# A change to a kernel

A Trainium2 kernel in Tile for eight cores. Each change is traced through the code before it is run; then its result is given, and at the end why.

## The inputs

From the reference program:

~~~python
D_MODEL = 1024
BATCH = 1
SEQ = 1024
DEPTH = 1
HEAD_DIM = 64
H_HGRN = 4
H_GLA = 6
H_RWKV = 6
W_HGRN = H_HGRN * HEAD_DIM
W_GLA = H_GLA * HEAD_DIM
W_RWKV = H_RWKV * HEAD_DIM
MIX_WIDTH = W_HGRN + W_GLA + W_RWKV
GLA_GATE_RANK = 16
GLA_GATE_NORMALIZER = 16.0
RWKV_DECAY_RANK = 64
RWKV_ICLR_RANK = 64
RWKV_GATE_RANK = 128
RWKV_GN_EPS = 64e-5
N_HGRN_COLS = 4 * W_HGRN
N_GLA_COLS = 4 * W_GLA + GLA_GATE_RANK
N_RWKV_COLS = 3 * W_RWKV + RWKV_DECAY_RANK + RWKV_ICLR_RANK + RWKV_GATE_RANK
N_IN = N_HGRN_COLS + N_GLA_COLS + N_RWKV_COLS
RWKV_SPLITS = [W_RWKV, 2 * W_RWKV, 3 * W_RWKV, 3 * W_RWKV + RWKV_DECAY_RANK,
               3 * W_RWKV + RWKV_DECAY_RANK + RWKV_ICLR_RANK]
D_FF = 4 * D_MODEL
CHUNK = 64
LN_EPS = 1e-5
RMS_EPS = 1e-5
F_MIN = 1e-30
DEEPNORM_ALPHA = (2.0 * DEPTH) ** 0.25
DEEPNORM_BETA = (8.0 * DEPTH) ** -0.25
kernel_name = "hybrid_hgrn2_gla_rwkv7_deepnorm_adaln"
_first_inputs = setup_float32
_narrow_inputs = setup_float32
~~~

The reference program's inputs, by name, type and shape, before any split over the cores:

~~~text
x: bfloat16 [1, 1024, 1024]
c: bfloat16 [1, 1024]
hgrn_lb_logits: bfloat16 [1, 256]
ada_w: bfloat16 [1, 1024, 6144]
ada_b: bfloat16 [1, 6144]
w_in: bfloat16 [1, 1024, 3984]
hgrn_norm_g: bfloat16 [1, 256]
gla_alpha_up: bfloat16 [1, 16, 384]
gla_alpha_b: bfloat16 [1, 384]
gla_norm_g: bfloat16 [1, 384]
rwkv_mu: bfloat16 [1, 1408]
rwkv_w0: bfloat16 [1, 384]
rwkv_w_up: bfloat16 [1, 64, 384]
rwkv_a0: bfloat16 [1, 384]
rwkv_a_up: bfloat16 [1, 64, 384]
rwkv_g_up: bfloat16 [1, 128, 384]
rwkv_k_k: bfloat16 [1, 384]
rwkv_k_a: bfloat16 [1, 384]
rwkv_r_k: bfloat16 [1, 6, 64]
rwkv_gn_g: bfloat16 [1, 384]
rwkv_gn_b: bfloat16 [1, 384]
w_out: bfloat16 [1, 1024, 1024]
ln1_g: bfloat16 [1, 1024]
ln1_b: bfloat16 [1, 1024]
mlp_w_up: bfloat16 [1, 1024, 4096]
mlp_w_down: bfloat16 [1, 4096, 1024]
ln2_g: bfloat16 [1, 1024]
ln2_b: bfloat16 [1, 1024]
~~~

## The kernel

This version passes the check below. Parts that the changes do not touch are left out, as marked.

~~~python
import contextlib
import numpy as np
import ml_dtypes
import concourse.bass as bass
from concourse import mybir
from concourse.libnrt import PhysicalAddress, get_dma_mask_from_physical, logical_to_physical_core_id
from concourse.kernels.custom_comms.mesh import tile_mesh_allgather_device
F32 = mybir.dt.float32
BF = mybir.dt.bfloat16
A = mybir.AluOpType
AF = mybir.ActivationFunctionType
AX = mybir.AxisListType
G8 = [list(range(8))]
ALPHA = 2.0 ** 0.25
P = 128
def input_shard_spec():
    return {}
def _level_mask(h):
    s = np.arange(P)[:, None]
    t = np.arange(P)[None, :]
    return ((s // h) % 2 == 0) & ((t // h) % 2 == 1) & (s // (2 * h) == t // (2 * h))
def _diag_mask(g):
    s = np.arange(P)[:, None]
    t = np.arange(P)[None, :]
    return (s // g == t // g) & (s <= t)
def _consts():
# ... lines 27 to 33 left out
    on = np.ones((64, 64))
# ... lines 35 to 41 left out
    tbl = np.zeros((8, P, 10), np.float32)
    for pid in range(8):
        tbl[pid, :, 0:8] = (np.arange(8) < pid)[None, :]
        tbl[pid, :, 8] = float(pid > 0)
        if pid > 0:
            tbl[pid, pid - 1, 9] = 1.0
    return f.astype(ml_dtypes.bfloat16), r.astype(ml_dtypes.bfloat16), tbl
NSLOT = 9
MH = 2 * P + 7 * 64
MG = MH + 4 * 64
MC = MG + 2 * 64
NMK = MC + P
LNEXP = "natural_log_exp_and_others"
def kernel(tc, ins, outs):
    nc = tc.nc
    V, S, PE, PL = nc.vector, nc.scalar, nc.tensor, nc.gpsimd
# ... lines 58 to 61 left out
    tbl_d = nc.inline_tensor(tblnp, name="ctbl")
    pid = nc.partition_id()
    st = contextlib.ExitStack()
    cp = st.enter_context(tc.sbuf_pool(name="cp", bufs=1))
    wp = st.enter_context(tc.sbuf_pool(name="wp", bufs=NSLOT))
    ps = st.enter_context(tc.psum_pool(name="ps", bufs=1))
    acc = st.enter_context(tc.psum_pool(name="acc", bufs=1))
    mixs = contextlib.ExitStack()
    mp = mixs.enter_context(tc.sbuf_pool(name="mp", bufs=1))
    def T(pool, shape, dt, name, tag=None, bufs=None):
        kw = {}
        if tag is not None:
            kw["tag"] = tag
        if bufs is not None:
            kw["bufs"] = bufs
        return pool.tile(shape, dt, name=name, **kw)
    def F3(name, shape=None, g=""):
        return T(mp, shape or [P, 3, P], F32, name, "f384" + g, 3)
    def B3(name, shape=None, g=""):
        return T(mp, shape or [P, 3, P], BF, name, "b384" + g, 2)
    def PS(shape, name, dt=F32, g=False):
        return ps.tile(shape, dt, name=name, tag="psg" if g else "psr", bufs=2 if g else 4)
    def after(later, *earlier):
        for e in earlier:
            tc.add_manual_dep(later.ins, e.ins.name, mybir.DependencyInfo(mybir.DependencyClass.NoSync, mybir.DependencyReason.SCHED_ONLY), reason="table order")
    fl = lambda t: t.rearrange("p a b -> p (a b)")
    def dep(later, earlier):
        tc.add_manual_dep(later.ins, earlier.ins.name, mybir.DependencyInfo(mybir.DependencyClass.Sync, mybir.DependencyReason.DATA), reason="dma order")
    def warm_pe(n, src, w=512):
        t = ps.tile([P, 512], F32, name="pwm", tag="psr", bufs=4)
        for _ in range(n):
            PE.matmul(t[:, 0:w], ident, src, start=True, stop=True)
    sync = nc.sync
    wdmas = []
    def wslot(name):
        return wp.tile([P, 4096], BF, name=name, tag="w")
    def wdma(o, i, after=None):
        d = sync.dma_start(out=o, in_=i)
        if len(wdmas) >= 2:
            dep(d, wdmas[-2])
        if after is not None:
            dep(d, after)
        wdmas.append(d)
        return d
    def load_cols(w, c0, n, name, after=None):
        t = wslot(name)
        v = t[:, 0:8 * n].rearrange("p (k n) -> p k n", k=8)
        wdma(v, w[:, c0:c0 + n].rearrange("(k p) n -> p k n", p=P), after)
        return v
    w_in = ins["w_in"][0]
    crow = T(mp, [8, P], BF, "crow")
    cst = T(cp, [P, 2 * P], BF, "cst")
    xt = T(cp, [P, 1024], BF, "xt")
    xlast = T(mp, [8, 1024], BF, "xlast")
    tbl = T(cp, [P, 10], F32, "tbl")
    prow = T(mp, [36, P], BF, "prow")
    prow2 = T(mp, [48, P], BF, "prow2")
    lw_ = T(mp, [65, 384], BF, "lw_")
    la_ = T(mp, [65, 384], BF, "la_")
    aup = T(mp, [17, 384], BF, "aup")
    gup = T(mp, [P, 384], BF, "gup")
    mk = T(mp, [P, NMK], BF, "mk")
    warm = T(cp, [P, 1], F32, "warm")
    lnb = T(cp, [P, 1], F32, "lnb")
    zr = T(cp, [1, 640], BF, "zr")
    V.memset(warm[:], 0.0)
    V.memset(lnb[:], float(10 * np.log(2.0)))
    V.memset(zr[:], 0.0)
    S.activation(warm[:], warm[:], AF.Tanh)
    sync.dma_start(out=crow[:], in_=ins["c"][0].rearrange("(b p) -> b p", p=P))
    sync.dma_start(out=cst[:], in_=cf_d[:])
    ada1 = wslot("ada1")[:, 0:2048].rearrange("p (k n) -> p k n", k=8)
    nc.scalar.dma_start(out=ada1, in_=ins["ada_w"][0, :, bass.ds(pid * 256, 256)].rearrange("(k p) n -> p k n", p=P))
    sync.dma_start(out=xt[:], in_=ins["x"][0, bass.ds(pid * P, P), :])
    RB = 2576
    sync.dma_start(out=prow2[:], in_=ins["ada_b"][0].rearrange("(b p) -> b p", p=P))
    sync.dma_start(out=xlast[:], in_=ins["x"][0].rearrange("(c q) d -> c q d", q=P)[:, P - 1, :])
    sync.dma_start(out=tbl[:], in_=tbl_d[bass.ds(pid, 1)].rearrange("a p c -> (a p) c"))
    w_hx = load_cols(w_in, RB + 1152, 256, "w_hx")
    rows = [("rwkv_mu", 0, 11), ("rwkv_k_k", 11, 3), ("rwkv_k_a", 14, 3), ("rwkv_r_k", 17, 3),
            ("ln1_g", 20, 8), ("ln1_b", 28, 8)]
    for nm, r0, n in rows:
        src = ins[nm][0]
        if nm == "rwkv_r_k":
            src = src.flatten()
        sync.dma_start(out=prow[r0:r0 + n, :], in_=src.rearrange("(b p) -> b p", p=P))
    ident = cst[:, 0:P]
    bones = cst[:, P:2 * P]
    Ut = T(mp, [P, 7, 6, P], BF, "Ut", "big")
    PL.memset(Ut[:, 0:4], 0.0)
    pc_ = PS([P, 8], "pc_", BF)
# ... lines 153 to 155 left out
    cth = T(mp, [P, 8], F32, "cth")
    S.activation(cth[:], cf32[:], AF.Tanh, scale=0.5)
    cact0 = T(mp, [P, 8], F32, "cact0")
    V.scalar_tensor_tensor(cact0[:], cth[:], 1.0, cf32[:], A.add, A.mult)
    cact = T(cp, [P, 8], BF, "cact")
    V.tensor_scalar(cact[:], cact0[:], 0.5, None, A.mult)
    pm1 = PS([P, 2], "pm1")
    for j in range(2):
        for k in range(8):
            PE.matmul(pm1[:, j:j + 1], ada1[:, k, j * P:(j + 1) * P], cact[:, k:k + 1], start=(k == 0), stop=(k == 7))
    m1 = T(cp, [P, 2], F32, "m1")
    m1c = V.tensor_copy(m1[:], pm1[:])
    m1all = T(cp, [P, 8, 2], F32, "m1all")
    tile_mesh_allgather_device(tc, m1all[:], m1[:], "R p f -> S p R f", replica_groups=G8)
    w_k = load_cols(w_in, RB + 384, 384, "w_k", m1c)
    sync.dma_start(out=lw_[0:64, :], in_=ins["rwkv_w_up"][0])
    sync.dma_start(out=lw_[64:65, :], in_=ins["rwkv_w0"][0:1, :])
    sync.dma_start(out=la_[0:64, :], in_=ins["rwkv_a_up"][0])
    sync.dma_start(out=la_[64:65, :], in_=ins["rwkv_a0"][0:1, :])
    w_r = load_cols(w_in, RB, 384, "w_r")
    w_v = load_cols(w_in, RB + 768, 384, "w_v")
    sync.dma_start(out=gup[:], in_=ins["rwkv_g_up"][0])
    sync.dma_start(out=aup[0:16, :], in_=ins["gla_alpha_up"][0])
    sync.dma_start(out=aup[16:17, :], in_=ins["gla_alpha_b"][0:1, :])
    wdma(mk[:], cr_d[:])
    w_gr = load_cols(w_in, 1024 + 1152, 400, "w_gr")
    w_hi = load_cols(w_in, 512, 512, "w_hi")
    w_hq = load_cols(w_in, 0, 512, "w_hq")
    bcp = T(cp, [P, 1408], BF, "bcp")
    boff = {}
    o0 = 0
    for nm in ("hgrn_norm_g", "gla_norm_g", "rwkv_gn_g", "rwkv_gn_b"):
        n = ins[nm].shape[-1]
        boff[nm] = bcp[:, o0:o0 + n]
        sync.dma_start(out=boff[nm], in_=ins[nm][0:1, :].to_broadcast([P, n]))
        o0 += n
    w_gk = load_cols(w_in, 1024 + 384, 384, "w_gk")
    w_gv = load_cols(w_in, 1024 + 768, 384, "w_gv")
    ada2 = wslot("ada2")[:].rearrange("p (k n) -> p k n", k=8)
    wdma(ada2, ins["ada_w"][0, :, bass.ds(pid * 512 + 2048, 512)].rearrange("(k p) n -> p k n", p=P))
    w_gq = load_cols(w_in, 1024, 384, "w_gq")
    wo = [load_cols(ins["w_out"][0], n * 512, 512, "w_o") for n in range(2)]
    PL.memset(Ut[:, 4:7], 0.0)
    Sb = T(mp, [P, 3, P], BF, "Sb")
    PL.memset(Sb[:], 0.0)
    Sw = T(mp, [P, 5, P], BF, "Sw")
    PL.memset(Sw[:], 0.0)
    rst = T(cp, [P, 3, P], F32, "rst")
    PL.memset(rst[:], 1.0)
    PL.memset(rst[:, :, 0:1], 0.0)
    th = T(mp, [65, P], BF, "th")
    PL.memset(th[64:65, :], 1.0)
# ... lines 208 to 211 left out
    X = T(mp, [P, 6, P], BF, "X")
    XT = T(mp, [P, 6, P], BF, "XT")
# ... lines 214 to 217 left out
    PE.transpose(pp2[:], prow2[:], ident[0:48, 0:48])
    adab = T(cp, [P, 48], F32, "adab")
    V.tensor_copy(adab[:], pp2[:])
    pp = PS([P, 36], "pp", BF)
    PE.transpose(pp[:], prow[:], ident[0:36, 0:36])
    prm = T(cp, [P, 36], F32, "prm")
    V.tensor_copy(prm[:], pp[:])
    mu = prm[:, 0:11]
    omu = T(cp, [P, 11], F32, "omu")
    V.tensor_scalar(omu[:], mu, -1.0, 1.0, A.mult, A.add)
    omka = T(cp, [P, 3], F32, "omka")
    V.tensor_scalar(omka[:], prm[:, 14:17], -1.0, 1.0, A.mult, A.add)
    px = [PS([P, 4, P], "px", BF), PS([P, 4, P], "px", BF)]
    for k in range(8):
        PE.transpose(px[k % 2][:, k // 2, :], xt[:, k * P:(k + 1) * P], ident)
    sel = T(mp, [8, 1], BF, "sel")
    V.tensor_copy(sel[:], tbl[0:8, 9:10])
    ph = PS([P, 8], "ph")
    for k in range(8):
        PE.matmul(ph[:, k:k + 1], xlast[:, k * P:(k + 1) * P], sel[:], start=True, stop=True)
    warm_pe(8, Ut[:, 0, 0:4, :])
    mod = T(cp, [P, 48], F32, "mod")
    V.tensor_tensor(mod[:, 0:16], m1all[:].rearrange("p a b -> p (a b)"), adab[:, 0:16], A.add)
    s1p = T(cp, [P, 8], F32, "s1p")
    V.tensor_scalar(s1p[:], mod[:, 8:16], 1.0, None, A.add)
    sh1 = mod[:, 0:8]
# ... lines 244 to 250 left out
    for k in range(8):
        o_, i_ = hT(k)[:, 1:129], px[k % 2][:, k // 2, :]
        if k % 2:
            S.activation(o_, i_, AF.Identity, scale=s1p[:, k:k + 1], bias=sh1[:, k:k + 1])
        else:
            V.tensor_scalar(o_, i_, s1p[:, k:k + 1], sh1[:, k:k + 1], A.mult, A.add)
    def zero_bank(dst):
        n = dst.shape[-1]
        PE.matmul(dst, zr[:, 512:640], zr[:, 0:n], start=True, stop=False, skip_group_check=True)
    oa = [acc.tile([P, 512], F32, name="oa%d" % i) for i in range(2)]
    zero_bank(oa[0][:])
    zero_bank(oa[1][:])
    def oacc(head, lhsT, rhs, w=64):
        c0 = head * 64
        b, o = divmod(c0, 512)
        assert o + w <= 512
        PE.matmul(oa[b][:, o:o + w], lhsT, rhs, start=False, stop=False, skip_group_check=True)
    def zfm(w, c0, n, name, halo):
        nb = n // P
        q = 129 if halo else P
        t = PS([P, 3 if halo else 4, q], name, g=not halo)
        for b in range(nb):
            for k in range(8):
                PE.matmul(t[:, b, :], w[:, k, c0 + b * P:c0 + (b + 1) * P], hT(k)[:, 129 - q:129], start=(k == 0), stop=(k == 7))
        return t
    def ztm(w, c0, n, name):
        t = PS([P, 512], name, g=True)
        for k in range(8):
            PE.matmul(t[:, 0:n], hT(k)[:, 1:129], w[:, k, c0:c0 + n], start=(k == 0), stop=(k == 7))
        return t
    sh = {}
    def shift_mix(z, nb, r0, name, tag):
        t1 = T(mp, [P, 3, P], F32, name + "_t", "smt", 2)
        o = T(mp, [P, nb, P], BF, name, tag)
        for b in range(nb):
            S.activation(t1[:, b, :], z[:, b, 1:129], AF.Copy, scale=omu[:, r0 + b:r0 + b + 1])
        for b in range(nb):
            V.scalar_tensor_tensor(o[:, b, :], z[:, b, 0:128], mu[:, r0 + b:r0 + b + 1], t1[:, b, :], A.mult, A.add)
        return o
    def rwkv():
# ... lines 291 to 323 left out
        DC = 0.5 * float(np.exp(-0.5))
# ... lines 325 to 347 left out
        AR = T(mp, [P, 3, 2, P], BF, "AR")
# ... lines 349 to 383 left out
        tb = T(mp, [P, 3, P], BF, "tb")
        after(PL.tensor_tensor(tb[:], rm[:], kn[:], A.mult), bke)
        for b in range(3):
            PL.tensor_scalar(tb[:, b, :], tb[:, b, :], prm[:, 17 + b:18 + b], None, A.mult)
# ... lines 388 to 390 left out
        ZA = T(mp, [P, 6, P], BF, "ZA")
        vt = T(mp, [P, 6, 64], BF, "vt")
        BKt = T(mp, [P, 2, 384], BF, "BKt")
        def half(t, l, odd):
            return t.rearrange("p a (c two w) -> p a c two w", two=2, w=1 << l)[:, :, :, odd, :]
        def tm_copies():
            pt1 = PS([P, 3, P], "pt1", BF)
            pvc = PS([P, 3, P], "pvc")
            for b in range(3):
                PE.transpose(pt1[:, b, :], ARs[:, b, 0, :], ident)
                PE.matmul(pvc[:, b, :], vm[:, b, :], mk[:, MC:MC + P], start=True, stop=True)
            S.copy(ZA[:, :, 64:128], pt1[:].rearrange("p a (h k) -> p (a h) k", h=2))
            S.copy(vt[:].rearrange("p h k -> p (h k)"), fl(pvc[:]))
        def tm_copies2():
            pt2 = PS([P, 6, P], "pt2", BF)
            for b in range(3):
                PE.transpose(pt2[:, b, :], BKe[:, 0, b, :], ident)
                PE.transpose(pt2[:, 3 + b, :], BKe[:, 1, b, :], ident)
            S.copy(BKt[:].rearrange("p a b -> p (a b)"), fl(pt2[:]))
            pz = PS([P, 6, 64], "pz")
            for h in range(6):
                PE.matmul(pz[:, h, :], Gm[:, h, 256:384], vt[:, h, :], start=True, stop=True)
            S.copy(ZA[:, :, 0:64], pz[:])
        for l in range(0, 7):
# ... lines 415 to 417 left out
            for g in range(2):
# ... lines 419 to 435 left out
                V.tensor_tensor(xo, xo, cw(pxt[:]), A.add)
                yield
            if l == 2:
                tm_copies()
# ... lines 440 to 449 left out
        XR = T(mp, [P, 3, 2, 64], BF, "XR")
# ... lines 451 to 464 left out
        tile_mesh_allgather_device(tc, XRall[:], XR[:].rearrange("p a c b -> p (a c b)"), "R p f -> S p R f", replica_groups=G8, stream="r")
        yield
        pq = PS([P, 3, P], "pq")
        PE.matmul(pq[:], ident, ARs[:, :, 1, :], start=True, stop=False, skip_group_check=True)
        for h in range(6):
            b, r = h // 2, 64 * (h % 2)
            PE.matmul(pq[r:r + 64, b, :], Wt[:, h, :], Gm[:, h, 128:256], start=False, stop=False, skip_group_check=True)
        Qt = T(mp, [P, 3, P], BF, "Qt")
        S.copy(Qt[:], pq[:])
        sh["Qt"] = Qt
        for h in range(6):
            oacc(10 + h, Gm[:, h, 384:512], vt[:, h, :])
            oacc(10 + h, Gm[:, h, 128:256], SA0[:, h, :])
        yield
        def bonus():
            pbn = PS([P, 6], "pbn")
            for b in range(3):
                PE.matmul(pbn[:, 2 * b:2 * b + 2], tb[:, b, :], bones[:, 0:P:64], start=True, stop=True)
            bon = T(mp, [P, 6], F32, "bon")
            V.tensor_copy(bon[:], pbn[:])
            pgt = PS([P, 384], "pgt")
            PE.matmul(pgt[:], sgb[:], gup[:], start=True, stop=True)
            gtt = B3("gtt", [P, 384])
            S.copy(gtt[:], pgt[:])
            gadd = T(mp, [P, 384], BF, "gadd")
            pbv = PS([P, 3, P], "pbv", BF)
            for b in range(3):
                PE.transpose(pbv[:, b, :], vm[:, b, :], ident)
            V.tensor_tensor(gadd[:].rearrange("p (h k) -> p h k", h=6), pbv[:].rearrange("p a (h k) -> p (a h) k", h=2), bon[:].unsqueeze(2).to_broadcast([P, 6, 64]), A.mult)
            V.tensor_tensor(gadd[:], gadd[:], boff["rwkv_gn_b"], A.add)
            V.tensor_tensor(gadd[:], gadd[:], gtt[:], A.mult)
            V.tensor_tensor(gmr[:, 640:1024], boff["rwkv_gn_g"], gtt[:], A.mult)
            sh["gadd"] = gadd
        sh["bonus"] = bonus
        xr = XRall[:].rearrange("p c (a t b) -> p c a t b", a=3, t=2)
        sh["gate"] = S.copy(Sall[:, 1], xr[:, 0, :, 1, :])
        for c in range(1, 7):
            for r in (0, 64):
                psn = PS([P, 3, 64], "psn")
                PE.matmul(psn[r:r + 64], ident[r:r + 64, r:r + 64], xr[r:r + 64, c, :, 1, :], start=True, stop=False, skip_group_check=True)
                for b in range(3):
                    PE.matmul(psn[r:r + 64, b, :], xr[r:r + 64, c, b, 0, :], Sall[r:r + 64, c, b, :], start=False, stop=False, skip_group_check=True)
                S.copy(Sall[r:r + 64, c + 1], psn[r:r + 64])
            if c < 4:
                warm_pe(6, xt[:, 0:P], P)
            yield
    def rwkv_fin():
        for r in (0, 64):
            (V.tensor_copy if r == 0 else S.copy)(Sb[r:r + 64, :, r:r + 64], Sall[r:r + 64, bass.ds(pid, 1), :, :].rearrange("p o a b -> p (o a) b"))
        for b in range(3):
            oacc(10 + 2 * b, sh["Qt"][:, b, :], Sb[:, b, :], w=P)
    Sall = T(mp, [P, 8, 3, 64], BF, "Sall")
    PL.memset(Sall[:, 0], 0.0)
    XG = T(mp, [P, 330], BF, "XG")
    bend = T(mp, [P, 5], F32, "bend")
    gmr = T(mp, [P, 1024], BF, "gmr")
    qins = {}
    def logsig(src, n, name):
        au = F3(name + "_a", [P, n, P], "g")
        S.activation(au[:], src, AF.Abs)
        S.activation(au[:], au[:], AF.Exp, scale=-1.0)
        after(S.activation(au[:], au[:], AF.Ln, bias=1.0), sh["pl3"])
        V.scalar_tensor_tensor(fl(au[:]), fl(src), 0.0, fl(au[:]), A.min, A.subtract)
        return au
    def gla(name, n, q, k, lg, ls, vtok, head0, pair0, levels, g, m0):
        A_ = lambda i: ("A%d" % i) if name == "g" else None
        nl = len(levels)
        b = T(mp, [P, n, P], F32, name + "_b", "B1" if name == "g" else "B2")
        V.tensor_tensor_scan(fl(b[:]), fl(rst[:, 0:n, :]), fl(lg[:]), 0.0, A.mult, A.add)
        V.tensor_scalar(bend[:, pair0:pair0 + n], b[:, :, 127], ls, None, A.mult)
        Ei = T(mp, [P, n, 2, P], BF, name + "_Ei")
        for p_ in range(n):
            S.activation(Ei[:, p_, 1, :], b[:, p_, :], AF.Exp, scale=-ls, bias=bend[:, pair0 + p_:pair0 + p_ + 1])
        ke = T(mp, [P, n, P], BF, name + "_ke", A_(4))
        V.tensor_tensor(ke[:], k[:], Ei[:, :, 1, :], A.mult)
        yield
        pk = PS([P, n, P], name + "_pk", BF, g=True)
        for p_ in range(n):
# ... lines 543 to 550 left out
        V.tensor_copy(xg[64:128, pair0:pair0 + n, :], pu[64:128, :, 64:128])
        yield
        D = T(mp, [P, nl + 1, n, P], F32, name + "_D", "gD")
        bv = b[:].rearrange("p a (c w) -> p (a c) w", w=g)
# ... lines 555 to 562 left out
        E = T(mp, [P, nl + 2, n, P], BF, name + "_E", "gE")
        S.activation(E[:, 0:nl + 1], D[:], AF.Exp, scale=ls)
        S.activation(E[:, nl + 1], D[:, 0], AF.Exp, scale=-ls)
        yield
        S.activation(Ei[:, :, 0, :], b[:], AF.Exp, scale=ls)
        qin = T(mp, [P, n, P], BF, name + "_qin", A_(5))
        PL.tensor_tensor(qin[:], q[:], Ei[:, :, 0, :], A.mult)
# ... lines 570 to 572 left out
        f4 = lambda t: t.rearrange("p a b c -> p a (b c)")
        V.tensor_tensor(f4(qh[:]), f4(E[:, 0:nl + 1]), fl(q[:]).unsqueeze(1).to_broadcast([P, nl + 1, n * P]), A.mult)
        PL.tensor_tensor(f4(kh[:]), f4(E[:, 1:nl + 2]), fl(k[:]).unsqueeze(1).to_broadcast([P, nl + 1, n * P]), A.mult)
        yield
        inner = [(0, nl)] + [(li, li - 1) for li in range(2, nl + 1)]
        ni = len(inner)
        sm = T(mp, [P, n, 2, ni + 1, 64], BF, name + "_sm")
        mv = mk[:, m0:m0 + (ni + 1) * 64].rearrange("p (i t) -> p i t", i=ni + 1)
        for p_ in range(n):
            for r in range(2):
# ... lines 583 to 589 left out
                V.tensor_tensor(sm[:, p_, r], pc[:], mv, A.mult)
            yield
            if p_ > 0:
                av(p_ - 1, sm, ni, head0, vtok)
        av(n - 1, sm, ni, head0, vtok)
        yield
    def av(p_, sm, ni, head0, vtok):
        def part(s0, s1, t0, i):
            PE.matmul(oa[b][t0:t0 + 64, o:o + 64], sm[s0:s1, p_, r, i, :], vtok[s0:s1, hd * 64:hd * 64 + 64], start=False, stop=False, skip_group_check=True)
        for r in range(2):
            hd = 2 * p_ + r
            b, o = divmod((head0 + hd) * 64, 512)
            for i in range(ni):
                part(0, 64, 0, i)
                if i:
                    part(64, 128, 64, i)
            part(0, 128, 64, ni)
    def silu_gate(t, z, n, normg, dst, name):
        t2 = B3(name + "_t2", [P, n], g="g")
        V.scalar_tensor_tensor(t2[:], t, 1.0, z, A.add, A.mult)
        PL.tensor_scalar(dst, t2[:], 0.5, None, A.mult)
        PL.tensor_tensor(dst, dst, normg, A.mult)
    def glah():
# ... lines 613 to 618 left out
        S.copy(hal[0:16, :], pha[:])
        yield
        zh_i = ztm(w_hi, 0, 512, "zh_i")
        hv = T(mp, [P, 256], BF, "hv", "A9")
        S.copy(hv[:], zh_i[:, 0:256])
        yield
        pl2 = S.preload_act_table_set("exp_and_others")
        after(pl2, sh["ln1"])
        sgl_t = F3("sgl_t", [P, 384], g="g")
        t1_ = S.activation(sgl_t[:], zg_r[:, 0:384], AF.Tanh, scale=0.5)
        shg_t = F3("shg_t", [P, 256], g="g")
        t2_ = S.activation(shg_t[:], zh_i[:, 256:512], AF.Tanh, scale=0.5)
        silu_gate(sgl_t[:], zg_r[:, 0:384], 384, boff["gla_norm_g"], gmr[:, 256:640], "sgl")
        silu_gate(shg_t[:], zh_i[:, 256:512], 256, boff["hgrn_norm_g"], gmr[:, 0:256], "shg")
        zh_q = zfm(w_hq, 0, 512, "zh_q", False)
        tq = F3("tq", [P, 2, P], g="g")
        t3_ = S.activation(tq[:], zh_q[:, 0:2, :], AF.Tanh, scale=0.5)
        pl3 = S.preload_act_table_set(LNEXP)
        for t_ in (t1_, t2_, t3_):
            after(t_, pl2)
            after(pl3, t_)
        sh["pl3"] = pl3
        yield
        hq = T(mp, [P, 2, P], BF, "hq", "A7")
        hq0 = B3("hq0", [P, 2, P], g="g")
        V.scalar_tensor_tensor(fl(hq0[:]), fl(tq[:]), 1.0, fl(zh_q[:, 0:2, :]), A.add, A.mult)
        PL.tensor_scalar(hq[:], hq0[:], 0.5 * 0.125, None, A.mult)
        hlog = logsig(zh_q[:, 2:4, :], 2, "hl")
        hkx = F3("hkx", [P, 2, P], g="g")
        V.tensor_tensor(hkx[:], hlog[:], zh_q[:, 2:4, :], A.subtract)
        hk = T(mp, [P, 2, P], BF, "hk", "A8")
        S.activation(hk[:], hkx[:], AF.Exp)
        V.tensor_scalar(hlog[:], hlog[:], float(np.log(1e-30)), None, A.max)
        yield
        pal = PS([P, 3, P], "pal", g=True)
        for b in range(3):
            PE.matmul(pal[:, b, :], aup[:, b * P:(b + 1) * P], hal[:], start=True, stop=True)
        glog = logsig(pal[:], 3, "gl")
        yield
        zg_k = zfm(w_gk, 0, 384, "zg_k", False)
        gk = T(mp, [P, 3, P], BF, "gk", "A1")
        S.copy(gk[:], zg_k[:, 0:3, :])
        yield
        zg_v = ztm(w_gv, 0, 384, "zg_v")
        gv = T(mp, [P, 384], BF, "gv", "A3")
        S.copy(gv[:], zg_v[:, 0:384])
        yield
        gq = T(mp, [P, 3, P], BF, "gq", "A2")
        gh = gla("h", 2, hq, hk, hlog, 1.0, hv, 0, 3, [64, 32, 16], 16, MH)
        gg = gla("g", 3, gq, gk, glog, 1.0 / 16.0, gv, 4, 0, [64], 64, MG)
        for g_ in (gh, gg, gh, gg):
            next(g_)
            yield
        V.tensor_copy(XG[:, 320:325], bend[:])
        V.tensor_tensor(XG[:, 325:330], bend[:], XG[:, 320:325], A.subtract)
        XGall = T(mp, [P, 8, 330], BF, "XGall")
        tile_mesh_allgather_device(tc, XGall[:], XG[:], "R p f -> S p R f", replica_groups=G8, stream="g")
        sh["XGall"] = XGall
        yield "sent"
        zg_q = zfm(w_gq, 0, 384, "zg_q", False)
        S.mul(gq[:], zg_q[:, 0:3, :], 0.125)
        yield
        for g_ in (gh, gh, gg, gg):
            next(g_)
            yield
        sh["gh"], sh["gg"] = gh, gg
    def coefs():
        XGall = sh["XGall"]
        cm = tbl[:, 0:8]
        lp = T(mp, [P, 5, 8], F32, "lp")
        V.tensor_tensor(lp[:], XGall[:, :, 320:325].rearrange("p c a -> p a c"), XGall[:, :, 325:330].rearrange("p c a -> p a c"), A.add)
        V.tensor_tensor(lp[:], lp[:], cm.unsqueeze(1).to_broadcast([P, 5, 8]), A.mult)
        rst8 = T(cp, [P, 5, 8], F32, "rst8")
        V.memset(rst8[:], 1.0)
        V.memset(rst8[:, :, 0:1], 0.0)
        ic = T(mp, [P, 5, 8], F32, "ic")
        V.tensor_tensor_scan(fl(ic[:]), fl(rst8[:]), fl(lp[:]), 0.0, A.mult, A.add)
        V.tensor_tensor(ic[:], ic[:, :, 7:8].to_broadcast([P, 5, 8]), ic[:], A.subtract)
        S.activation(ic[:], ic[:], AF.Exp)
        cf_ = T(mp, [P, 5, 8], F32, "cf_")
        V.tensor_tensor(cf_[:], ic[:], cm.unsqueeze(1).to_broadcast([P, 5, 8]), A.mult)
        Wc = T(mp, [P, 5, 7, 64], BF, "Wc", "big")
        for p_ in range(5):
            eng = V if p_ in (0, 1, 2) else PL
            eng.tensor_tensor(Wc[:, p_], XGall[:, 0:7, p_ * 64:p_ * 64 + 64], cf_[:, p_, 0:7].unsqueeze(2).to_broadcast([P, 7, 64]), A.mult)
        yield
        pws = PS([P, 5, 64], "pws")
        for c in range(7):
            PE.matmul(pws[:], ident, Wc[:, :, c, :], start=(c == 0), stop=(c == 6))
            if c == 2:
                yield
        yield
        V.tensor_copy(Sw[0:64, :, 0:64], pws[0:64])
        V.tensor_copy(Sw[64:128, :, 64:128], pws[64:128])
        for p_ in range(5):
            src = qins["g"][:, p_, :] if p_ < 3 else qins["h"][:, p_ - 3, :]
            oacc(4 + 2 * p_ if p_ < 3 else 2 * (p_ - 3), src, Sw[:, p_, :], w=P)
    def modrest():
        pm2 = PS([P, 4], "pm2", g=True)
        for j in range(4):
            for k in range(8):
                PE.matmul(pm2[:, j:j + 1], ada2[:, k, j * P:(j + 1) * P], cact[:, k:k + 1], start=(k == 0), stop=(k == 7))
        m2 = T(cp, [P, 4], F32, "m2")
        V.tensor_copy(m2[:], pm2[:])
        m2all = T(cp, [P, 8, 4], F32, "m2all")
        tile_mesh_allgather_device(tc, m2all[:], m2[:], "R p f -> S p R f", replica_groups=G8, stream="m2")
        yield
        PL.tensor_tensor(mod[:, 16:48], m2all[:].rearrange("p a b -> p (a b)"), adab[:, 16:48], A.add)
        PL.tensor_scalar(s2p[:], mod[:, 32:40], 1.0, None, A.add)
# ... lines 728 to 731 left out
        PL.tensor_scalar(g1p[:, 8:16], mod[:, 40:48], 1.0, None, A.add)
        yield
        gate_bcast(0, gbc1)
        yield
    def fold(pieces, eng=None):
        for i in pieces:
            k, n = divmod(i, 2)
            (eng or V).tensor_tensor(wo[n][:, k, :], wo[n][:, k, :], gbc1[:, n * 512:(n + 1) * 512], A.mult)
    s2p = T(cp, [P, 8], F32, "s2p")
    hsc = T(cp, [P, 8], F32, "hsc")
    hbi = T(cp, [P, 8], F32, "hbi")
    g1p = T(cp, [P, 16], BF, "g1p")
    gbc1 = T(cp, [P, 1024], BF, "gbc1")
    def gate_bcast(i, dst):
        for hf in range(2):
            pgb = PS([P, 4, P], "pgb")
            for j in range(4):
                c_ = i * 8 + hf * 4 + j
                PE.matmul(pgb[:, j, :], g1p[:, c_:c_ + 1].to_broadcast([P, P]), ident, start=True, stop=True)
            S.copy(dst[:, hf * 512:(hf + 1) * 512], fl(pgb[:]))
    R, G, M2 = rwkv(), glah(), modrest()
    def step(g, n=1):
        for _ in range(n):
            if next(g, "end") == "end":
                return
    step(R, 16)
    step(G, 7)
    step(M2, 1)
    step(G, 5)
    step(R)
    step(G, 100)
    oT = T(cp, [P, 8, P], BF, "oT")
    og = T(mp, [P, 1024], BF, "og", "xlast")
    osq = T(mp, [P, 16, 64], BF, "osq", "big")
    ssm = T(mp, [P, 16], F32, "ssm")
    var = T(mp, [P, 16], F32, "var")
    rs = T(mp, [P, 16], F32, "rs")
    on = T(mp, [P, 16, 64], BF, "on", "h_qh")
    onf = on[:].rearrange("p h k -> p (h k)")
    hd = lambda t: t.rearrange("p (h k) -> p h k", k=64)
    oA, oB, oR = hd(oa[0][:]), hd(oa[1][:, 0:128]), hd(oa[1][:, 128:512])
    aI = T(mp, [P, 2, P], BF, "aI")
    AH = 1.1875
    PL.tensor_scalar(aI[:, 0, :], ident, AH, None, A.mult)
    PL.tensor_scalar(aI[:, 1, :], ident, ALPHA - AH, None, A.mult)
    def out_part(k0, k1, last=False):
        poT = PS([P, k1 - k0, P], "poT", BF)
        for k in range(k0, k1):
            PE.transpose(poT[:, k - k0, :], og[:, k * P:(k + 1) * P], ident)
        V.tensor_copy(oT[:, k0:k1], poT[:])
        for n in range(2):
            for k in range(k0, k1):
                PE.matmul(po[n][:], oT[:, k, :], wo[n][:, k, :], start=False, stop=last and k == k1 - 1, skip_group_check=True)
    po = []
    def po_init():
        po.extend(PS([P, 512], "po", g=True) for n in range(2))
        for n in range(2):
            for i in range(2):
                PE.matmul(po[n][:], aI[:, i, :], xt[:, n * 512:(n + 1) * 512], start=(i == 0), stop=False, skip_group_check=True)
            yield
    def rms(h0, h1, eps_):
        V.tensor_reduce(ssm[:, h0:h1], osq[:, h0:h1], AX.X, A.add)
        V.tensor_scalar(var[:, h0:h1], ssm[:, h0:h1], 1.0 / 64, eps_, A.mult, A.add)
        after(S.activation(var[:, h0:h1], var[:, h0:h1], AF.Ln), sh["pl3"])
        S.activation(rs[:, h0:h1], var[:, h0:h1], AF.Exp, scale=-0.5)
    def norms():
        parts = ((0, 8, oA), (8, 10, oB), (10, 16, oR))
        for h0, h1, src in parts:
            S.activation(osq[:, h0:h1], src, AF.Square)
        rms(0, 10, 1e-5)
        rms(10, 16, 64e-5)
        for h0, h1, src in parts:
            V.tensor_tensor(on[:, h0:h1], src, rs[:, h0:h1].unsqueeze(2).to_broadcast([P, h1 - h0, 64]), A.mult)
            if h0 == 8:
                V.tensor_tensor(og[:, 0:640], onf[:, 0:640], gmr[:, 0:640], A.mult)
                out_part(0, 5)
        V.tensor_tensor(onf[:, 640:1024], onf[:, 640:1024], gmr[:, 640:1024], A.mult)
        V.tensor_tensor(og[:, 640:1024], onf[:, 640:1024], sh["gadd"][:], A.add)
        out_part(5, 8, True)
    ET = mybir.EngineType
    C, PI = coefs(), po_init()
    step(sh["gh"], 4)
    with tc.manual_schedule(engines={ET.PE, ET.DVE, ET.Activation, ET.Pool}):
        step(M2, 1)
        step(C)
        warm_pe(3, xt[:, 0:512])
        step(M2, 1)
        fold(range(10), PL)
        step(R)
        step(sh["gg"])
        step(R)
        step(sh["gg"])
        step(R)
        step(sh["gg"])
        sh["bonus"]()
        step(R)
        step(C)
        step(sh["gg"])
        step(R)
        step(C)
        fold((10, 11, 12))
        step(PI)
        step(R)
        step(C)
        step(PI)
        rwkv_fin()
        fold((13, 14, 15))
        warm_pe(8, xt[:, 0:512])
        norms()
        warm_pe(12, xt[:, 0:512])
    wu = []
    for n in range(8):
        wu.append(load_cols(ins["mlp_w_up"][0], n * 512, 512, "w_u", sh["gate"] if n == 1 else None))
    mixs.close()
    fp = st.enter_context(tc.sbuf_pool(name="fp", bufs=1, reuse_waits="tile"))
    wp2 = st.enter_context(tc.sbuf_pool(name="wp2", bufs=8, reuse_waits="tile"))
    wd = []
    for hf in range(2):
        for n in range(4):
            t = wp2.tile([P, 4096], BF, name="w_d", tag="w2")
            v = t[:].rearrange("p (k n) -> p k n", k=8)
            wdma(v, ins["mlp_w_down"][0, n * 1024:(n + 1) * 1024, hf * 512:(hf + 1) * 512].rearrange("(k p) n -> p k n", p=P))
            wd.append(v)
    lnp = T(fp, [P, 4, 1024], BF, "lnp")
    for i, nm in enumerate(("ln1_g", "ln1_b", "ln2_g", "ln2_b")):
        nc.scalar.dma_start(out=lnp[:, i, :], in_=ins[nm][0:1, :].to_broadcast([P, 1024]))
    eps = T(fp, [P, 1], F32, "eps")
    V.memset(eps[:], 1e-5)
    def ln_scale(stt, name):
        ag = T(fp, [P, 2], F32, name + "_ag")
        V.bn_aggr(ag[:], stt.rearrange("p a b -> p (a b)"))
        r = T(fp, [P, 3], F32, name + "_r")
        after(S.activation(r[:, 0:1], ag[:, 1:2], AF.Ln, bias=eps[:]), sh["pl3"])
        S.activation(r[:, 1:2], r[:, 0:1], AF.Exp, scale=-0.5)
        V.scalar_tensor_tensor(r[:, 2:3], ag[:, 0:1], -1.0, r[:, 1:2], A.mult, A.mult)
        return ag[:, 0:1], r[:, 1:2], r[:, 2:3]
    st1 = T(fp, [P, 2, 6], F32, "st1")
    for n in range(2):
        V.bn_stats(st1[:, n, :], po[n][:])
    mu1, rs1, nb1 = ln_scale(st1[:], "l1")
    n1 = [T(fp, [P, 512], BF, "n1%d" % n) for n in range(2)]
    V.tensor_scalar(n1[0][:], po[0][:], mu1, rs1, A.subtract, A.mult)
    S.activation(n1[1][:], po[1][:], AF.Identity, scale=rs1, bias=nb1)
    h2 = [T(fp, [P, 4, P], BF, "h2%d" % n) for n in range(2)]
    for n in range(2):
        pxx1 = PS([P, 4, P], "pxx1", BF)
        for k in range(4):
            PE.transpose(pxx1[:, k, :], n1[n][:, k * P:(k + 1) * P], ident)
        for k in range(4):
            c = 4 * n + k
            if n:
                S.activation(h2[n][:, k, :], pxx1[:, k, :], AF.Identity, scale=hsc[:, c:c + 1], bias=hbi[:, c:c + 1])
            else:
                V.tensor_scalar(h2[n][:, k, :], pxx1[:, k, :], hsc[:, c:c + 1], hbi[:, c:c + 1], A.mult, A.add)
    aT = T(fp, [P, 32, P], BF, "aT")
    x1 = T(fp, [P, 1024], F32, "x1")
    gbc2 = T(fp, [P, 1024], BF, "gbc2")
    oall = [T(fp, [P, 8, 512], BF, "oall%d" % i) for i in range(2)]
    for i in range(2):
        PL.memset(fl(oall[i][:]), 0.0)
    for n in range(8):
        pu = PS([P, 4, P], "pup")
        for j in range(4):
            for k in range(8):
                PE.matmul(pu[:, j, :], wu[n][:, k, j * P:(j + 1) * P], h2[k // 4][:, k % 4, :], start=(k == 0), stop=(k == 7))
        rl = T(fp, [P, 4, P], BF, "rl", "rl", 2)
        S.activation(rl[:], pu[:], AF.Relu)
        V.tensor_tensor(aT[:, 4 * n:4 * n + 4, :], rl[:], rl[:], A.mult)
        if n == 2:
            for i in range(2):
                PL.tensor_tensor(x1[:, i * 512:(i + 1) * 512], n1[i][:], lnp[:, 0, i * 512:(i + 1) * 512], A.mult)
            PL.tensor_tensor(x1[:], x1[:], lnp[:, 1, :], A.add)
        if n == 4:
            gate_bcast(1, gbc2)
    t2 = T(fp, [P, 1024], F32, "t2")
    st2 = T(fp, [P, 4, 6], F32, "st2")
    for i, (c0, w) in enumerate(((0, 512), (512, 256), (768, 256))):
        pd = acc.tile([P, 512], F32, name="pd", tag="oa%d" % (i % 2))
# ... lines 910 to 916 left out
    mu2, rs2, nb2 = ln_scale(st2[:], "l2")
    n2 = T(fp, [P, 1024], BF, "n2")
    V.tensor_scalar(n2[:, 0:512], t2[:, 0:512], mu2, rs2, A.subtract, A.mult)
    S.activation(n2[:, 512:1024], t2[:, 512:1024], AF.Identity, scale=rs2, bias=nb2)
    x2 = [T(fp, [P, 512], BF, "x2%d" % i) for i in range(2)]
    for hf in range(2):
        sl = slice(hf * 512, (hf + 1) * 512)
        i_ = V.tensor_tensor(x2[hf][:], n2[:, sl], lnp[:, 2, sl], A.mult)
        if hf:
            after(i_, last)
        last = V.tensor_tensor(x2[hf][:], x2[hf][:], lnp[:, 3, sl], A.add)
    for hf in range(2):
        nc.sync.dma_start(out=out[0, 0:P, hf * 512:(hf + 1) * 512], in_=x2[hf][:])
    phys = lambda l, arm: logical_to_physical_core_id(l, arm.node_id_4, trn_type="TRN2")
    with tc.collective(replica_groups=G8, shared_outs=[o[:] for o in oall], sems=2, stream="o") as cc:
        for arm in tc.SwitchCoreId([mybir.EngineType.Pool]):
            rank = arm.logical % 8
            dst = phys(arm.logical - rank, arm)
            pa = PhysicalAddress.from_phys(dst, node_id=arm.node_id_4)
            for hf in range(2):
                if rank:
                    cc.remote_dma(oall[hf][:, rank], x2[hf][:], remote_sem=cc.sems[hf], pid=pa.pnc, routing_id=pa.rid,
                                  dma_engine_mask=get_dma_mask_from_physical(phys(arm.logical, arm), dst))
                else:
                    n = sum(get_dma_mask_from_physical(phys(arm.logical + r, arm), dst).bit_count() for r in range(1, 8))
                    if hf == 0:
                        cc.wait_entry_barrier(synchronizes=[o[:] for o in oall])
                    cc.wait_inc(cc.sems[hf], n, acquire=[oall[hf][:]])
    for hf in range(2):
        sl = slice(hf * 512, (hf + 1) * 512)
        nc.sync.dma_start(out=out[0, P:, sl].rearrange("(r p) d -> p r d", p=P), in_=oall[hf][:, 1:8])
    st.close()
~~~

## The check

Each version is built for the chip and then run in the instruction-level simulator with its race detector on. The run must end, and the outputs must be finite and agree with the reference within bounds. A version can fail by a data race, a semaphore race, a deadlock, NaN or inf, wrong values, a read of memory that it has not written, or a refusal by the build. The simulator fills memory that was never written with NaN and refuses most reads of bytes that still belong to an earlier tile. Tile gives a tile its slot at its first write; tiles of one tag take their slots in the order in which the code first writes them, while other ready work may be reordered; a deadlock over slots is found when the kernel is built.

## Change 1, to the kernel above

~~~diff
--- before.py
+++ after.py
@@ -125,6 +125,10 @@
     lnb = T(cp, [P, 1], F32, "lnb")
     zr = T(cp, [1, 640], BF, "zr")
     V.memset(warm[:], 0.0)
+    eps1 = T(cp, [P, 1], F32, "eps1")
+    eps64 = T(cp, [P, 1], F32, "eps64")
+    V.memset(eps1[:], 1e-5)
+    V.memset(eps64[:], 64e-5)
     V.memset(lnb[:], float(10 * np.log(2.0)))
     V.memset(zr[:], 0.0)
     S.activation(warm[:], warm[:], AF.Tanh)
@@ -189,10 +193,10 @@
         boff[nm] = bcp[:, o0:o0 + n]
         sync.dma_start(out=boff[nm], in_=ins[nm][0:1, :].to_broadcast([P, n]))
         o0 += n
+    ada2 = wslot("ada2")[:].rearrange("p (k n) -> p k n", k=8)
+    wdma(ada2, ins["ada_w"][0, :, bass.ds(pid * 512 + 2048, 512)].rearrange("(k p) n -> p k n", p=P))
     w_gk = load_cols(w_in, 1024 + 384, 384, "w_gk")
     w_gv = load_cols(w_in, 1024 + 768, 384, "w_gv")
-    ada2 = wslot("ada2")[:].rearrange("p (k n) -> p k n", k=8)
-    wdma(ada2, ins["ada_w"][0, :, bass.ds(pid * 512 + 2048, 512)].rearrange("(k p) n -> p k n", p=P))
     w_gq = load_cols(w_in, 1024, 384, "w_gq")
     wo = [load_cols(ins["w_out"][0], n * 512, 512, "w_o") for n in range(2)]
     PL.memset(Ut[:, 4:7], 0.0)
@@ -475,7 +479,6 @@
         for h in range(6):
             oacc(10 + h, Gm[:, h, 384:512], vt[:, h, :])
             oacc(10 + h, Gm[:, h, 128:256], SA0[:, h, :])
-        yield
         def bonus():
             pbn = PS([P, 6], "pbn")
             for b in range(3):
@@ -490,12 +493,16 @@
             pbv = PS([P, 3, P], "pbv", BF)
             for b in range(3):
                 PE.transpose(pbv[:, b, :], vm[:, b, :], ident)
+            yield
             V.tensor_tensor(gadd[:].rearrange("p (h k) -> p h k", h=6), pbv[:].rearrange("p a (h k) -> p (a h) k", h=2), bon[:].unsqueeze(2).to_broadcast([P, 6, 64]), A.mult)
+            yield
             V.tensor_tensor(gadd[:], gadd[:], boff["rwkv_gn_b"], A.add)
+            yield
             V.tensor_tensor(gadd[:], gadd[:], gtt[:], A.mult)
             V.tensor_tensor(gmr[:, 640:1024], boff["rwkv_gn_g"], gtt[:], A.mult)
             sh["gadd"] = gadd
-        sh["bonus"] = bonus
+        sh["bonus"] = bonus()
+        yield
         xr = XRall[:].rearrange("p c (a t b) -> p c a t b", a=3, t=2)
         sh["gate"] = S.copy(Sall[:, 1], xr[:, 0, :, 1, :])
         for c in range(1, 7):
@@ -513,6 +520,9 @@
             (V.tensor_copy if r == 0 else S.copy)(Sb[r:r + 64, :, r:r + 64], Sall[r:r + 64, bass.ds(pid, 1), :, :].rearrange("p o a b -> p (o a) b"))
         for b in range(3):
             oacc(10 + 2 * b, sh["Qt"][:, b, :], Sb[:, b, :], w=P)
+    rst8 = T(cp, [P, 5, 8], F32, "rst8")
+    PL.memset(rst8[:], 1.0)
+    PL.memset(rst8[:, :, 0:1], 0.0)
     Sall = T(mp, [P, 8, 3, 64], BF, "Sall")
     PL.memset(Sall[:, 0], 0.0)
     XG = T(mp, [P, 330], BF, "XG")
@@ -678,7 +688,7 @@
         zg_q = zfm(w_gq, 0, 384, "zg_q", False)
         S.mul(gq[:], zg_q[:, 0:3, :], 0.125)
         yield
-        for g_ in (gh, gh, gg, gg):
+        for g_ in (gh, gg, gh, gg):
             next(g_)
             yield
         sh["gh"], sh["gg"] = gh, gg
@@ -688,13 +698,13 @@
         lp = T(mp, [P, 5, 8], F32, "lp")
         V.tensor_tensor(lp[:], XGall[:, :, 320:325].rearrange("p c a -> p a c"), XGall[:, :, 325:330].rearrange("p c a -> p a c"), A.add)
         V.tensor_tensor(lp[:], lp[:], cm.unsqueeze(1).to_broadcast([P, 5, 8]), A.mult)
-        rst8 = T(cp, [P, 5, 8], F32, "rst8")
-        V.memset(rst8[:], 1.0)
-        V.memset(rst8[:, :, 0:1], 0.0)
+        yield
         ic = T(mp, [P, 5, 8], F32, "ic")
         V.tensor_tensor_scan(fl(ic[:]), fl(rst8[:]), fl(lp[:]), 0.0, A.mult, A.add)
+        yield
         V.tensor_tensor(ic[:], ic[:, :, 7:8].to_broadcast([P, 5, 8]), ic[:], A.subtract)
         S.activation(ic[:], ic[:], AF.Exp)
+        yield
         cf_ = T(mp, [P, 5, 8], F32, "cf_")
         V.tensor_tensor(cf_[:], ic[:], cm.unsqueeze(1).to_broadcast([P, 5, 8]), A.mult)
         Wc = T(mp, [P, 5, 7, 64], BF, "Wc", "big")
@@ -755,14 +765,14 @@
             if next(g, "end") == "end":
                 return
     step(R, 16)
+    step(G, 5)
+    step(M2, 1)
     step(G, 7)
-    step(M2, 1)
-    step(G, 5)
     step(R)
     step(G, 100)
     oT = T(cp, [P, 8, P], BF, "oT")
     og = T(mp, [P, 1024], BF, "og", "xlast")
-    osq = T(mp, [P, 16, 64], BF, "osq", "big")
+    osq = T(mp, [P, 16, 64], BF, "osq")
     ssm = T(mp, [P, 16], F32, "ssm")
     var = T(mp, [P, 16], F32, "var")
     rs = T(mp, [P, 16], F32, "rs")
@@ -791,53 +801,61 @@
             yield
     def rms(h0, h1, eps_):
         V.tensor_reduce(ssm[:, h0:h1], osq[:, h0:h1], AX.X, A.add)
-        V.tensor_scalar(var[:, h0:h1], ssm[:, h0:h1], 1.0 / 64, eps_, A.mult, A.add)
-        after(S.activation(var[:, h0:h1], var[:, h0:h1], AF.Ln), sh["pl3"])
+        after(S.activation(var[:, h0:h1], ssm[:, h0:h1], AF.Ln, scale=1.0 / 64, bias=eps_[:]), sh["pl3"])
         S.activation(rs[:, h0:h1], var[:, h0:h1], AF.Exp, scale=-0.5)
-    def norms():
-        parts = ((0, 8, oA), (8, 10, oB), (10, 16, oR))
+    def norms(parts):
         for h0, h1, src in parts:
             S.activation(osq[:, h0:h1], src, AF.Square)
-        rms(0, 10, 1e-5)
-        rms(10, 16, 64e-5)
+        rms(parts[0][0], parts[-1][1], eps1 if len(parts) == 2 else eps64)
+        yield
         for h0, h1, src in parts:
             V.tensor_tensor(on[:, h0:h1], src, rs[:, h0:h1].unsqueeze(2).to_broadcast([P, h1 - h0, 64]), A.mult)
-            if h0 == 8:
-                V.tensor_tensor(og[:, 0:640], onf[:, 0:640], gmr[:, 0:640], A.mult)
-                out_part(0, 5)
-        V.tensor_tensor(onf[:, 640:1024], onf[:, 640:1024], gmr[:, 640:1024], A.mult)
-        V.tensor_tensor(og[:, 640:1024], onf[:, 640:1024], sh["gadd"][:], A.add)
-        out_part(5, 8, True)
+        if len(parts) == 2:
+            V.tensor_tensor(og[:, 0:640], onf[:, 0:640], gmr[:, 0:640], A.mult)
+            yield
+            out_part(0, 5)
+        else:
+            V.tensor_tensor(onf[:, 640:1024], onf[:, 640:1024], gmr[:, 640:1024], A.mult)
+            V.tensor_tensor(og[:, 640:1024], onf[:, 640:1024], sh["gadd"][:], A.add)
+            yield
+            out_part(5, 8, True)
+        yield
     ET = mybir.EngineType
-    C, PI = coefs(), po_init()
+    C, PI, NG, NR, BN = coefs(), po_init(), norms(((0, 8, oA), (8, 10, oB))), norms(((10, 16, oR),)), sh["bonus"]
     step(sh["gh"], 4)
+    step(M2, 2)
     with tc.manual_schedule(engines={ET.PE, ET.DVE, ET.Activation, ET.Pool}):
-        step(M2, 1)
+        step(sh["gg"])
         step(C)
-        warm_pe(3, xt[:, 0:512])
-        step(M2, 1)
+        step(BN)
+        step(C)
+        step(BN)
+        step(C)
+        step(sh["gg"])
+        step(C)
         fold(range(10), PL)
-        step(R)
+        step(BN, 2)
         step(sh["gg"])
         step(R)
-        step(sh["gg"])
+        step(C)
         step(R)
-        step(sh["gg"])
-        sh["bonus"]()
+        step(C)
         step(R)
         step(C)
         step(sh["gg"])
         step(R)
-        step(C)
-        fold((10, 11, 12))
-        step(PI)
+        step(NG)
+        step(PI, 2)
         step(R)
-        step(C)
-        step(PI)
+        step(NG)
+        step(R)
+        fold((10, 11))
+        step(NG)
         rwkv_fin()
-        fold((13, 14, 15))
-        warm_pe(8, xt[:, 0:512])
-        norms()
+        fold((12, 13))
+        step(NR)
+        fold((14, 15))
+        step(NR, 2)
         warm_pe(12, xt[:, 0:512])
     wu = []
     for n in range(8):
@@ -855,14 +873,11 @@
     lnp = T(fp, [P, 4, 1024], BF, "lnp")
     for i, nm in enumerate(("ln1_g", "ln1_b", "ln2_g", "ln2_b")):
         nc.scalar.dma_start(out=lnp[:, i, :], in_=ins[nm][0:1, :].to_broadcast([P, 1024]))
-    eps = T(fp, [P, 1], F32, "eps")
-    V.memset(eps[:], 1e-5)
     def ln_scale(stt, name):
         ag = T(fp, [P, 2], F32, name + "_ag")
         V.bn_aggr(ag[:], stt.rearrange("p a b -> p (a b)"))
         r = T(fp, [P, 3], F32, name + "_r")
-        after(S.activation(r[:, 0:1], ag[:, 1:2], AF.Ln, bias=eps[:]), sh["pl3"])
-        S.activation(r[:, 1:2], r[:, 0:1], AF.Exp, scale=-0.5)
+        sh[name] = PL.tensor_scalar(r[:, 1:2], ag[:, 1:2], 1e-5, -0.5, A.add, A.pow)
         V.scalar_tensor_tensor(r[:, 2:3], ag[:, 0:1], -1.0, r[:, 1:2], A.mult, A.mult)
         return ag[:, 0:1], r[:, 1:2], r[:, 2:3]
     st1 = T(fp, [P, 2, 6], F32, "st1")
@@ -888,7 +903,7 @@
     gbc2 = T(fp, [P, 1024], BF, "gbc2")
     oall = [T(fp, [P, 8, 512], BF, "oall%d" % i) for i in range(2)]
     for i in range(2):
-        PL.memset(fl(oall[i][:]), 0.0)
+        after(PL.memset(fl(oall[i][:]), 0.0), sh["l1"])
     for n in range(8):
         pu = PS([P, 4, P], "pup")
         for j in range(4):
~~~

### Trace

1. Hunks in diff order.
 - cp gains `eps1`, `eps64` ([P,1] F32), with V memsets.
 - `ada2` is loaded before `w_gk`/`w_gv` (tag "w", 9 slots).
 - `bonus` becomes a generator with three yields. The yield before its definition moves after `sh["bonus"] = bonus()`.
 - `rst8` is filled by PL at kernel level.
 - The glah tail steps gh, gg, gh, gg (tags "gD", "gE").
 - `coefs` gains three yields.
 - G/M2 stepping goes from 7/1/5 to 5/1/7.
 - `osq` leaves tag "big".
 - `rms` folds scale and bias into Ln; `norms` is a generator per part.
 - The manual block is reordered, with `step(M2, 2)` ahead of it.
 - `ln_scale` uses PL add/pow, and fp `eps` goes.
 - The `oall` memsets follow `sh["l1"]`.

2. `eps1`/`eps64`: each is fully memset (1e-5, 64e-5) before use. `rms(parts[0][0], parts[-1][1], eps1 if len(parts) == 2 else eps64)` gives (0,10,1e-5) and (10,16,64e-5), as before. Ln(ssm/64 + eps) equals the old two-operation form. A [P,1] SBUF bias with an immediate scale is an ACTIVATE operand form that the Trainium skill states.

3. Weight slots. First writes run ada1, w_hx, w_k, w_r, w_v, w_gr, w_hi, w_hq, ada2: nine tiles, nine slots. Then w_gk needs a release (ada1, read only by the early pm1 matmuls), w_gv the next (w_hx), w_gq w_k, wo0 w_r, wo1 w_v. Could a load wait for its own consumer? ada1 and the four rwkv weights are read by work that needs none of w_gk, w_gv or wo. The chain `dep(d, wdmas[-2])` points only backwards. wu0..wu7 later take w_gr, w_hi, w_hq, ada2, w_gk, w_gv, w_gq, wo0; wo0's last reader is out_part(5,8), which does not read wu. No cycle.

4. Is `sh["bonus"]` set before `BN = sh["bonus"]`? The yield count in R's left-out lines is not visible. The six trips c=1..6 each yield, and the old block held six `step(R)`, after which rank 7 read Sall[7]. So 17 earlier steps had to reach the yield after oacc. The moved yield keeps the count, and the 17th step now also assigns `sh["bonus"]`. New manual R steps: after the third gg, after C5, after C6, after gg4, after PI, after the second NG: six. c=6 is done before `rwkv_fin`.

5. BN segments: PSUM work through pbv; gadd multiply; add; gtt multiply with `sh["gadd"]`. The steps are 1, 1, 2: four, so `gadd` and `gmr[:, 640:1024]` are written before NR. pbv holds one of four "psr" buffers between BN1 and BN2; only C2 (a V scan) lies between, so nothing waits on it.

6. C now has six yields, so seven segments. Calls: one after gg1, after BN1, after BN2, after gg2, after R1, R2 and R3: seven. C4 writes Wc, C5 does c=0..2, C6 c=3..6, C7 copies to Sw and runs the five oacc. pws lives from C5 to C7 over R2 and R3. Each R trip's psn tiles are copied out within the trip and its warm tile has no reader, so three buffers suffice. `rst8` is written by PL before the scan reads it.

7. gg with n=3: p0 yield; p1 yield; av(0), p2 yield; av(1), av(2), yield. Four calls in the block cover this. gh with n=2 needs three yields; `step(sh["gh"], 4)` covers it before the block.

8. The swap gh, gg, gh, gg. At its third yield gh has written D and E; gg then wants the tags "gD" and "gE", one buffer each, while E_h is still read in gh's next segment by the qh multiply (V) and kh multiply (PL). Is this a slot deadlock? E_g's first write (ACT) waits for E_h's release, which depends on all accessors of E_h, the later-coded ones included. Those readers need E_h, hq, hk and gh's own outputs, nothing from gg. This code is before `tc.manual_schedule`, so ready V and PL work passes the blocked ACT write. D_h's last readers are the two exps of the same segment. First-write order E_h, E_g is still satisfiable. No cycle in the printed lines; the allocations of qh/kh are left out, though tag "h_qh" on `on` shows qh is per name.

9. M2 after five G steps: pm2 takes "psg" (2 buffers). By the printed yields the five end after pal and glog, so zg_r, zh_i, zh_q and pal have their consumers coded. Two extra hidden yields would move the point back to where zh_q alone is open; one buffer remains. Gather m2 is still coded before gather g. `step(M2, 2)` writes g1p, then gbc1, before `fold(range(10), PL)`; old code did both inside.

10. NG. Segments: squares and rms; `on` and `og[:, 0:640]`; out_part(0,5). Three `step(NG)` calls. The first comes after gg4 and C7, so heads 0..9 are final in oA and oB. `step(PI, 2)` opens po[0] and po[1] before the third; both take "psg", whose earlier users are coded before. Fold 0..9 covers k=0..4.

11. PSUM sharing. oB and oR lie in oa[1]. NG's ACT and V reads of oB are coded before `rwkv_fin` writes columns 128:512, and NR's Square after it. Does one bank collide? The pages describe hardware that raises a collision for a matmul write against a read in one bank and quadrant; these accesses are on one tile, so Tile orders them across engines. No zeroing matmul touches the bank in between, so has_written stays set.

12. NR comes after folds 12 and 13: step 1 squares and rms(10,16); folds 14 and 15; then `step(NR, 2)` does on, og with gadd, out_part(5,8,True). Folds 10..15 precede the matmuls at k=5..7.

13. `osq` leaves "big": 2048 bytes per partition more in mp; the total cannot be formed. Wc then shares "big" with Ut only, and Ut's readers ended in R's levels.

14. `ln_scale`: `PL.tensor_scalar(r[:, 1:2], ag[:, 1:2], 1e-5, -0.5, A.add, A.pow)` reads and writes SBUF only, so the ban on GpSimd touching PSUM is not met. (var+1e-5)^-0.5 equals the former exp(-0.5 ln). r[:, 0:1] is now unwritten; the return gives only r[:, 1:2] and r[:, 2:3]. Whether pow is accepted on GpSimd, the Trainium skill does not say; this stays a residual risk. `sh["l1"]` is assigned before the memsets use it, on the same engine, with no backward edge. The entry barrier still synchronizes `oall` before remote writes. No printed line uses the old `eps`.

15. Weighing. All generator counts come out: R 6, C 7, BN 4, gg 4, NG 3, NR 3, PI 2, M2 3. No fault is certain. The riskiest new access is E_g's write into the "gE" buffer while E_h is still to be read; it closes through the release depending on E_h's `V.tensor_tensor(f4(qh[:]), ...)` and `PL.tensor_tensor(f4(kh[:]), ...)`, free to run ahead. Next come the pow on Pool and the 2 KiB. The forecast is a pass; if not, a deadlock or a build refusal.

Verdict before the run: it passes the check (chance of passing: 77 in 100).

### Result

The version was refused by the build.

~~~text
AssertionError: tensor_scalar on nc.gpsimd: op0=add and op1=pow must each be one of bypass, add, subtract, mult, max, min, is_equal, is_gt, is_ge, is_le, is_lt, the Pool engine's TENSOR_SCALAR op set (neuron-cc: NCC_IXCG966 "Instruction engine check failed (Pool)"; a bit-vector op pair is a Vector-engine-only form there, NCC_IBIR766). not_equal and the bit-vector ops run on nc.vector.tensor_scalar; divide, pow, mod and abs_max on neither engine's tensor_scalar
~~~

## Trying a fix

Step 14 left open whether `A.pow` is accepted on GpSimd. The message settles it: `op0=add` is in Pool's set, `op1=pow` runs on neither engine's `tensor_scalar`. A repair keeps the legal add on Pool as the `sh["l1"]` anchor and takes the power by Ln and Exp on ScalarE.

~~~diff
--- before.py
+++ after.py
@@ -878,5 +878,7 @@
         V.bn_aggr(ag[:], stt.rearrange("p a b -> p (a b)"))
         r = T(fp, [P, 3], F32, name + "_r")
-        sh[name] = PL.tensor_scalar(r[:, 1:2], ag[:, 1:2], 1e-5, -0.5, A.add, A.pow)
+        sh[name] = PL.tensor_scalar(r[:, 0:1], ag[:, 1:2], 1e-5, None, A.add)
+        after(S.activation(r[:, 0:1], r[:, 0:1], AF.Ln), sh["pl3"])
+        S.activation(r[:, 1:2], r[:, 0:1], AF.Exp, scale=-0.5)
         V.scalar_tensor_tensor(r[:, 2:3], ag[:, 0:1], -1.0, r[:, 1:2], A.mult, A.mult)
         return ag[:, 0:1], r[:, 1:2], r[:, 2:3]
~~~

Pool now executes only an add with no second operation, a form the kernel already builds. Exp(-0.5 ln(var + 1e-5)) is the earlier formula, and `sh["l1"]` remains a Pool instruction, so the `oall` edges stay on one queue. No tile is added. The refusal came while the instruction was being created, so scheduling may still reveal a fault: the `gE` order, the PSUM buffers in the manual block, or the extra 2 KiB of `osq`. A pass remains likelier. Chance of passing: 77 in 100.

The patched version passed the check.

The pass confirms that Pool accepts the lone add and that the feared faults (`gE`, PSUM buffers, the 2 KiB of `osq`) did not appear; the patched version was not run on a chip. The patch cures the fault. It gives up a power computed wholly on Pool: two ScalarE activations return behind the add. The `after(...)` edges on the `oall` memsets stay.

## Why change 1 failed

Which operators a `tensor_scalar` may name depends on the engine that runs it, and the build's assertion, quoted in its message, states the set for Pool. As the message reports it, the refusal rests on the engine and its two operators, not on shapes, memory or timing. Moving the line to `nc.vector` would have been refused too. Before the change these lines were safe because the power was taken by `AF.Ln` and `AF.Exp` on ScalarE.

On a chip. The build refuses this version, so no program exists and nothing reaches a chip.

The trace in hindsight. Step 14 quoted the deciding line and then let it go. It checked the memory of the operands and the algebra, and called the acceptance of pow on GpSimd a residual risk; step 15 still forecast a pass, with the `gE` buffer of step 8 as the riskiest access. The printed code gave a warning: every other printed `PL.tensor_scalar` uses only mult or add, `A.pow` stands nowhere else in the printed lines, and the passing `ln_scale` went through `AF.Ln` and `AF.Exp` for this very power. The printed code does not state the allowed set itself; that comes from the message.

The slot order that step 8 examined and the extra 2048 bytes of step 13 stand unchanged in the patched version, which passed.

To carry over. When a change moves a `tensor_scalar` to `nc.gpsimd`, or gives one that runs there a new operator, check both ops against the Pool set that the message lists. By the same message divide, pow, mod and abs_max run on neither engine's `tensor_scalar`, so this power needs another form, such as the `AF.Ln` and `AF.Exp` pair of the patched version.
